# A change to a kernel

A Trainium2 kernel in raw Bass. Each change is traced through the code before it is run; then its result is given, and at the end why.

## The inputs

From the reference program:

~~~python
D_MODEL = 1024
BATCH = 1
SEQ = 128
DEPTH = 1
DEC_BATCH = 1
DEC_SEQ = 256
PAST_LEN = 128
GRID_W = 64
D_MIX = D_MODEL
D_RNN = D_MIX // 2
D_FOURIER = D_MIX - D_RNN
RNN_HEADS = 8
RNN_HEAD_DIM = D_RNN // RNN_HEADS
CONV_W = 4
CONV_LEFT = 2
RG_C = 8.0
FOURIER_GROUPS = 4
FOURIER_GROUP_DIM = D_FOURIER // FOURIER_GROUPS
D_IN = 2 * D_RNN + D_FOURIER
N_GROUPS = 4
EXPERTS_PER_GROUP = 4
N_EXPERTS = N_GROUPS * EXPERTS_PER_GROUP
TOP_K = 2
D_EXPERT = D_MODEL // 2
ALPHA = (2.0 * DEPTH) ** 0.25
BETA = (8.0 * DEPTH) ** -0.25
LN_EPS = 1e-5
N_MOD = 6
kernel_name = "hybrid_rglru_fnet_hmoe_flow_step"
~~~

The reference program's inputs, by name, type and shape:

~~~text
x_prompt: float32 [1, 128, 1024]
x_sample: float32 [1, 256, 1024]
state_rglru: float32 [1, 1, 2, 512]
c: float32 [1, 1024]
c_ctx: float32 [1024]
ln_in_g: float32 [1024]
ln_in_b: float32 [1024]
w_ada: float32 [1, 1024, 6144]
b_ada: float32 [1, 6144]
w_in: float32 [1, 1024, 1536]
conv_w: float32 [1, 4, 512]
conv_b: float32 [1, 512]
rg_wa: float32 [1, 2, 8, 64, 64]
rg_ba: float32 [1, 2, 512]
rg_wi: float32 [1, 2, 8, 64, 64]
rg_bi: float32 [1, 2, 512]
rg_lam: float32 [1, 2, 512]
fn_w: float32 [1, 4, 128, 128]
fn_b: float32 [1, 512]
w_out: float32 [1, 1024, 1024]
ln1_g: float32 [1, 1024]
ln1_b: float32 [1, 1024]
router_g_w: float32 [1, 1024, 4]
router_g_b: float32 [1, 4]
router_e_w: float32 [1, 1024, 16]
router_e_b: float32 [1, 16]
ex_w_gate: float32 [1, 16, 1024, 512]
ex_w_up: float32 [1, 16, 1024, 512]
ex_w_down: float32 [1, 16, 512, 1024]
ln2_g: float32 [1, 1024]
ln2_b: float32 [1, 1024]
~~~

## The kernel

This version passes the check below. Parts that the changes do not touch are left out, as marked.

~~~python
from contextlib import ExitStack
import numpy as np
import concourse.bass as bass
from concourse import mybir
F32 = mybir.dt.float32
F32R = mybir.dt.float32r
BF16 = mybir.dt.bfloat16
I32 = mybir.dt.int32
ALU = mybir.AluOpType
ACT = mybir.ActivationFunctionType
AX = mybir.AxisListType
P = 128
D = 1024
KD = D // P
SEQ = 128
LAT = 256
TOK = SEQ + LAT
NT = TOK // P
DR = D // 2
CR = DR // P
FG = 4
NE = 16
NG = 4
EPG = NE // NG
# ... lines 25 to 27 left out
ALPHA = 2.0 ** 0.25
LN_EPS = 1e-5
W = SEQ + 3 + LAT + 1
# ... lines 31 to 33 left out
XW = W + 3
UNIT = 4096
# ... lines 36 to 38 left out
HALF = P // 2
CAP = P
PASSES = TOK // CAP
NSLOT = 2 * TOK
HS = NSLOT // 2
XCOL = NSLOT + CAP
NU = 3 * NE
LAST = NE - 1
G2_AT = NE - 3
C_ID = 0
# ... lines 49 to 55 stand in the diff
F_CH, F_CTX, F_LAT = 0, 256, 384
F_TRI = F_LAT + 2 * LAT
NDFT = F_TRI + 2 * P
A_C, A_CTX, A_BADA, A_LNG, A_LNB, A_CW, A_CB, A_L1G, A_L1B, NA = 0, 8, 16, 64, 72, 80, 96, 100, 108, 116
B_BA, B_BI, B_LAM, B_ST, B_FB, NB = 0, 8, 16, 24, 32, 36
SH1, SC1, G1, SH2, SC2, G2 = range(6)
def constants():
    c = np.zeros((P, NCONST), np.float32)
    c[:, C_ID:C_ID + P] = np.eye(P)
    c[:, C_IOTA:C_IOTA + NSLOT] = np.arange(NSLOT)
    c[:, C_COD16:C_COD16 + NE] = NE - np.arange(NE)
    c[:, C_COD4:C_COD4 + NG] = NG - np.arange(NG)
    c[:, C_ROW] = np.arange(P) % HALF
    for pb in range(PASSES):
        c[:, C_ROW + 1 + pb] = np.arange(P) + pb * CAP
# ... lines 71 to 76 stand in the diff
    f = np.zeros((P, NDFT), np.float32)
    co, si = dft(P)
    f[:, 0:P], f[:, P:2 * P] = co, si
    f[:, F_TRI:F_TRI + P] = np.triu(np.ones((P, P)), 1)
# ... lines 81 to 90 left out
def build(nc, t):
    ctx = ExitStack()
    with ctx:
        def sem(name):
            return ctx.enter_context(nc.semaphore(name))
        def at(name, off, shape, dt=F32):
            return nc.alloc_sbuf_tensor_at(name, shape, dt, offset=off)
        base = (nc._sbuf_addr_for_side("left") + 31) // 32 * 32
        RB = UNIT * 4
        ring = [at(f"ring{s}", base + s * RB, [P, UNIT]) for s in range(RING)]
        o = base + RING * RB
        xn = at("xn", o, [P, NT, D])
        o += NT * D * 4
        place = [o]
        def keep(name, shape, dt=F32):
            n = int(np.prod(shape[1:])) * (2 if dt == BF16 else 4)
            n = (n + 31) // 32 * 32
            place[0] += n
            return at(name, place[0] - n, shape, dt)
        cst = keep("cst", [P, NCONST])
        tri_ones = keep("tri_ones", [P, 2, P], BF16)
        marks16 = keep("marks16", [P, NT, NE], BF16)
        before16 = keep("before16", [P, NT, NE], BF16)
        modT = keep("modT", [P, 6 * KD, 2])
        mrow = keep("mrow", [P, 512])
        cols = keep("cols", [P, NA + NB])
        cond = keep("cond", [P, KD, 2])
        cond32 = keep("cond32", [P, KD, 32])
        cmod = keep("cmod", [P, 2, KD, 2])
        bga = keep("bga", [P, 16])
        spl = keep("spl", [P, 6, 8])
        stat = keep("stat", [P, NT, 16])
        stin = keep("stin", [P, 16])
        small = keep("small", [P, 8])
        pw = keep("pw", [P, 2, NT])
        wk = keep("wk", [P, 2, NT])
        comb = keep("comb", [P, NT, NE])
        totoff = keep("totoff", [P, 2, NE])
# ... lines 129 to 135 stand in the diff
        rt = keep("rt", [P, 8, NT, NE])
        rs = keep("rs", [P, 12, NT])
        seltmp = at("seltmp", router0, [P, TOK])
        A0 = place[0]
        tts3 = at("tts3", A0 + 6144, [P, NT, D])
        tts = [tts3[:, i, :] for i in range(NT)]
        h2T = at("h2T", A0 + 18432, [P, KD, TOK])
# ... lines 143 to 149 stand in the diff
        Prow = at("Prow", A0 + 9216, [P, 2, TOK])
        selA = at("selA", A0 + 26624, [P, 2, HS])
        xTa = at("xTa", A0 + 12288, [P, KD // 2, XCOL])
        xTb = at("xTb", rows0, [P, KD // 2, XCOL])
        assert 12288 + KD // 2 * XCOL * 4 <= 26624 and KD // 2 * XCOL * 4 <= 16384
        xs = [at("xs0", A0 + 26624, [P, KD, CAP]), at("xs1", A0 + 30720, [P, KD, CAP])]
        sg = at("sg", A0 + 34816, [P, FE])
        hid = at("hid", A0 + 36864, [P, FE])
        hTs = at("hTs", A0 + 38912, [P, KF, CAP])
        selT = [at("selT0", A0 + 40960, [P, TOK], F32R), at("selT1", A0 + 70016, [P, TOK], F32R)]
        y12 = at("y12", A0 + 43008, [P, NT, D])
        yh = at("yh", A0, [P, D], F32R)
        yl = at("yl", A0 + 4096, [P, D], F32R)
        yh2 = at("yh2", A0 + 30720, [P, D], F32R)
        yl2 = at("yl2", A0 + 34816, [P, D], F32R)
        gsum = at("gsum", A0 + 26624, [P, D])
        ring.append(at("ring6", rows0 + 4 * D * 4, [P, UNIT]))
        g2r = at("g2r", rows0 + 4 * D * 4, [P, 2, D])
        ln2 = at("ln2", rows0 + 6 * D * 4, [P, 2, D])
# ... lines 169 to 176 stand in the diff
        dft = at("dft", o, [P, NDFT]); o += NDFT * 4
        maps = at("maps", o, [P, 2, FG * P]); o += 2 * FG * P * 4
        fnw = at("fnw", o, [P, FG, P]); o += FG * P * 4
        hfb = at("hfb", o, [P, 2, W]); o += 2 * W * 4
        nyq = at("nyq", o, [P, FG, HALF + P]); o += FG * (HALF + P) * 4
        assert o <= end
        rows = at("rows", rows0, [P, 8, D])
        o = A0
        gtmp = at("gtmp", o, [P, 3, 4, W])
        pos = at("pos", o, [P, 2, D])
        o += max(3 * 4 * W * 4, 2 * D * 4)
        xc = at("xc", o, [P, CR, W]); o += CR * W * 4
        xpad = at("xpad", o, [P, CR, XW + 1])
        fold = at("fold", o, [P, FG, TOK]); o += CR * (XW + 1) * 4
        lnin = at("lnin", o, [P, 2, D])
        wbd = at("wbd", o, [P, 16, P]); o += 16 * P * 4
        assert o <= B0, (o, B0)
        yfs = at("yfs", B0, [P, CR, TOK])
        assert CR * TOK * 4 <= 6272
        rowA = at("rowA", B0 + 2 * RB, [P, P])
        rowB = at("rowB", B0 + 2 * RB + P * 4, [P, P])
        PS = ctx.enter_context(nc.psum_tensor("PS", [P, 8, 512], F32))
        s = {n: sem(n) for n in (
            "const_in iota_in rowA_in rowB_in lnin_in wbd_in smallw_in ln1_in ln2_in rtr_in cols_ps "
            "cols_sb cond_done zeroed ln_xhat xT_ps xT_sb mrow_sb modT_ps mod_sb h_done win_ps win_sb "
            "conv_done gate_ps gate_act rec_v mult_done q_done ta_done sq_done scan_done gelu_t gelu_th "
# ... lines 203 to 209 stand in the diff
            "g2_ps g2_sb fin_done "
            "out_done var_done root_done").split()}
        pos_in = [sem(f"pos_in{i}") for i in range(NT - 1)]
        x_in = [sem(f"x_in{i}") for i in range(NT)]
# ... lines 214 to 235 left out
        GATE_AFTER = {4: 0, 5: 2, 9: 4, 10: 6}
        ADA = [(SH1, 0), (SC1, 0), (SH1, 1), (SC1, 1), (G1, 0), (G1, 1), (SH2, 0), (SH2, 1), (SC2, 0), (SC2, 1),
               (G2, 0), (G2, 1)]
# ... lines 239 to 245 stand in the diff
            t["ex_w_down"][0].rearrange("e (k p) n -> p e k n", p=P),
        ]
        ring_base = [sum(1 for u in range(NP1) if (u + 1) % RING == k) if k < RING else 0 for k in range(SLOTS)]
        def unit(e, j):
            if j < 2:
                return j if e == 0 else 3 * e - 1 + j
            return min(3 * e + 4, NU - 1)
        order = sorted((unit(e, j), e, j) for e in range(NE) for j in range(3))
# ... lines 254 to 257 left out
        def used(eng, v):
            need(eng, "unit_used", v + 1)
        def tokens_of(eng, e):
            return eng.value_load(cnt[0:1, 1 + e:2 + e], min_val=0, max_val=TOK)
        def fork(eng, n, few, many):
            with eng.If(n > HALF):
                many()
            with eng.Else():
                few()
        def most_of(eng):
            return eng.value_load(cnt[0:1, 0:1], min_val=0, max_val=TOK)
        def overflow(eng, most, body):
            with eng.If(most > CAP):
                with eng.Fori(1, PASSES) as pb:
                    with eng.If(most > pb * CAP):
                        with eng.Fori(0, NE) as e:
                            body(pb * NE + e - NE, pb, e)
# ... lines 275 to 283 left out
        def _(sp):
            for i in range(NT):
                tokens = t["x_prompt"][0] if i == 0 else t["x_sample"][0, (i - 1) * P:i * P]
                sp.dma_start(xn[:, i, :], tokens).then_inc(x_in[i], 16)
                if i > 0:
                    sp.dma_start(pos[:, i - 1, :], t["pos"][(i - 1) * P:i * P]).then_inc(pos_in[i - 1], 16)
            for u, (src, c0) in enumerate(p1_units):
                if u >= RING:
                    sp.wait_ge(s["p1_used"], used_before.get(u, u + 1 - RING))
# ... lines 293 to 301 left out
                if u == 12:
                    sp.dma_start(cst[:, C_IOTA:], t["const"][:, C_IOTA:]).then_inc(s["iota_in"], 16)
            for v, e, j in order:
                if v < RING:
                    sp.wait_ge(s["p1_used"], NP1 + 1 - RING + v)
                elif v < SLOTS:
                    sp.wait_ge(s["x1_done"], NT)
# ... lines 309 to 316 left out
            def again(k, pb, e):
                sp.wait_ge(s["ov_acc"], k * NT + 1)
                for j in range(3):
                    sp.dma_start(unit3(ring[j], D if j == 2 else 512),
                                 experts[j][:, bass.ds(e, 1)].rearrange("p a k n -> p (a k) n")).then_inc(s["ov_in"], 16)
            overflow(sp, most, again)
            for i in range(NT):
                sp.wait_ge(s["fin_done"], i + 1)
                dst = t["y_prompt"][0] if i == 0 else t["y_sample"][0, (i - 1) * P:i * P]
                sp.dma_start(dst, y12[:, i, :]).then_inc(s["out_done"], 16)
            sp.wait_ge(s["out_done"], 16 * NT)
        @block.scalar
        def _(act):
            n_step = [0]
            def root(n):
                i = n % NT
                act.wait_ge(s["var_done"], n + 1)
                act.activation(stat[:, i, 13:14], stat[:, i, 13:14], ACT.Sqrt).then_inc(s["root_done"], 1)
            def link(ins):
                n_step[0] += 1
                ins.then_inc(s["act_step"], 1)
                act.wait_ge(s["act_step"], n_step[0])
            act.dma_start(rowA[0:NA, :], t["colsA"]).then_inc(s["rowA_in"], 16)
            act.dma_start(cst[:, 0:C_IOTA], t["const"][:, 0:C_IOTA]).then_inc(s["const_in"], 16)
# ... lines 341 to 348 left out
            def ada_rows(n):
                act.wait_ge(s["p1_used"], ADA_COUNT[n])
                need(act, "modT_ps", n)
                act.copy(mrow[:, :], PS[:, ABANK[n], :]).then_inc(s["mrow_sb"], 1)
            def x_cols(i):
                if i == 0:
                    act.wait_ge(s["zeroed"], 3)
                for hf in range(2):
                    act.wait_ge(s["xT_ps"], 2 * i + hf + 1)
                    act.copy(hT[:, 4 * hf:4 * hf + 4, TC[i]:TC[i] + P],
# ... lines 359 to 368 left out
            def gate(it):
# ... lines 370 to 379 left out
                link(act.activation(tr, PS[:, 4, 0:W], ACT.Tanh, bias=bga[:, 4 * d + c:4 * d + c + 1], scale=0.5))
                act.activation(q_, PS[:, 5, 0:W], ACT.Tanh, bias=bga[:, 8 + 4 * d + c:9 + 4 * d + c], scale=0.5)\
# ... lines 382 to 390 left out
            for w in range(12):
                if w in GATE_WITHIN:
                    gate(GATE_WITHIN[w])
                if w % 4 == 3:
                    act.wait_ge(s["p1_used"], 5 + w // 4)
# ... lines 396 to 398 left out
                src = PS[:, w % 4, 0:W]
                if w < 4:
                    act.copy(xpad[:, c, 2:2 + W], src).then_inc(s["win_sb"], 1)
                elif w < 8:
                    act.copy(xf[:, c, :], src).then_inc(s["win_sb"], 1)
                else:
                    act.copy(gr[:, c, :], src).then_inc(s["win_sb"], 1)
# ... lines 406 to 409 left out
                if w == 8:
                    act.wait_ge(s["maps_ps"], 1)
                    act.copy(maps[:, :, :], PS[:, 6:8, :]).then_inc(s["maps_sb"], 1)
            def z_copy(g):
# ... lines 414 to 416 left out
                act.copy(Z[:, g % 2, :], PS[:, 6 + g % 2, 0:TOK]).then_inc(s["z_sb"], 1)
# ... lines 418 to 423 left out
            act.copy(tri_ones[:, :, :], dft[:, F_TRI:].rearrange("p (a n) -> p a n", n=P)).then_inc(s["tri_done"], 1)
            ada_rows(4)
            act.wait_ge(s["gelu_t"], CR)
# ... lines 427 to 429 left out
            act.wait_ge(s["yr_done"], CR)
            for r in range(6):
                act.wait_ge(s["row_ps"], r + 1)
                act.copy(rows[:, r, :], PS[:, 6:8, :].rearrange("p a n -> p (a n)")).then_inc(s["row_sb"], 1)
                if r == 1:
                    root(NT)
                if r == 0:
                    for k, n in enumerate(("ln1_g", "ln1_b")):
                        act.dma_start(rows[:, 6 + k, :], t[n].partition_broadcast(P)).then_inc(s["ln1_in"], 16)
            def h2_copies(i):
                act.wait_ge(s["h2T_ps"], i + 1)
                act.copy(h2T[:, :, i * P:(i + 1) * P], PS[:, 2 * i:2 * i + 2, :].rearrange("p a (k n) -> p (a k) n", n=P))\
                    .then_inc(s["h2T_sb"], 1)
            def h2_high(i):
                act.wait_ge(s["h2_done"], i + 1)
# ... lines 445 to 463 stand in the diff
                dst = (xTa if k < KD // 2 else xTb)[:, k % (KD // 2), h * HS:(h + 1) * HS]
                act.copy(dst, PS[:, 4 + n % 4, 0:HS]).then_inc(s["disp_sb"], 1)
            act.wait_ge(s["route_done"], 1)
            for n in range(KD):
                if n == 0:
                    act.wait_ge(s["h2lo"], NT)
                    act.wait_ge(s["lg_ps"], 1)
                x_out(n)
# ... lines 472 to 496 stand in the diff
                fork(act, counts[e],
                     lambda: act.activation(sg[:, 0:FE // 2], PS[:, 0, 0:FE // 2], ACT.Tanh, scale=0.5)
                     .then_inc(s["sg_done"], 1),
                     lambda: act.activation(sg[:, :], PS[:, 0, :], ACT.Tanh, scale=0.5).then_inc(s["sg_done"], 1))
            def hid_out(e):
                act.wait_ge(s["ht_ps"], e + 1)
                if e:
                    used(act, unit(e - 1, 2))
                fork(act, counts[e],
                     lambda: act.copy(hTs[:, 0:2, :], PS[:, 2, 0:2 * P].rearrange("p (c n) -> p c n", n=P))
                     .then_inc(s["hts_done"], 1),
                     lambda: act.copy(hTs[:, :, :], PS[:, 2, :].rearrange("p (c n) -> p c n", n=P))
                     .then_inc(s["hts_done"], 1))
            def y_out(e):
                used(act, unit(e, 2))
                if e < LAST:
                    need(act, "c_ps", NT * e)
                need(act, "yl_done", e)
                if e == 0:
                    act.wait_ge(s["disp_sb"], 2 * KD)
                dst = y_parts(e)[0]
# ... lines 518 to 524 stand in the diff
                if n == 0:
                    used(act, unit(NE - 2, 0))
                act.wait_ge(s["g2_ps"], n + 1)
                act.copy(g2r[:, n // 2, (n % 2) * 512:(n % 2 + 1) * 512], PS[:, 7, :]).then_inc(s["g2_sb"], 1)
            for e in range(NE):
                if e + 1 < NE:
# ... lines 531 to 536 left out
                if e + 2 < NE:
                    x_in(e + 2)
# ... lines 539 to 544 left out
            def again(k, pb, e):
                off = act.value_load(cnt[0:1, bass.ds(pb * NE + e + 1 + NE, 1)], min_val=0, max_val=NSLOT)
                act.wait_ge(s["ov_acc"], k * NT + 1)
                act.copy(xs[0][:, 0:KD // 2, :], xTa[:, :, bass.ds(off, CAP)])
                act.copy(xs[0][:, KD // 2:, :], xTb[:, :, bass.ds(off, CAP)]).then_inc(s["ov_xs"], 1)
# ... lines 550 to 552 left out
                act.copy(hTs[:, :, :], PS[:, 2, :].rearrange("p (c n) -> p c n", n=P)).then_inc(s["ov_hts"], 1)
                act.wait_ge(s["ov_y"], k + 1)
                act.copy(yh[:, :], PS[:, 3:5, :].rearrange("p a n -> p (a n)")).then_inc(s["ov_yh"], 1)
# ... lines 556 to 559 left out
        def _(dve):
# ... lines 561 to 565 left out
            def link(ins):
                step(ins)
                dve.wait_ge(s["dve_step"], n_step[0])
            def norm_var(x, st):
                step(dve.bn_stats(st[:, 0:6], x[:, 0:512]))
                link(dve.bn_stats(st[:, 6:12], x[:, 512:1024]))
                link(dve.bn_aggr(st[:, 12:14], st[:, 0:12].rearrange("p (a b) -> p a b", b=6)))
                dve.tensor_scalar(st[:, 13:14], st[:, 13:14], LN_EPS, None, ALU.add).then_inc(s["var_done"], 1)
# ... lines 574 to 577 left out
            def norm_stats(x, st):
                norm_var(x, st)
# ... lines 580 to 591 left out
            for i in range(NT):
                dve.wait_ge(x_in[i], 16)
                if i > 0:
                    dve.wait_ge(pos_in[i - 1], 16)
                    link(dve.tensor_tensor(xn[:, i, :], xn[:, i, :], pos[:, i - 1, :], ALU.add))
                norm_stats(xn[:, i, :], stat[:, i, :])
                dve.tensor_scalar(xn[:, i, :], xn[:, i, :], stat[:, i, 12:13], stat[:, i, 13:14],
# ... lines 599 to 615 left out
            def mod_out(n):
                c0 = ADA[n][0] * KD + 4 * ADA[n][1]
                dve.wait_ge(s["modT_ps"], next(g for g in ADA_GROUPS if g > n))
                dve.tensor_tensor(modT[:, c0:c0 + 4, :], PS[:, 7, 2 * c0:2 * c0 + 8].rearrange("p (n s) -> p n s", s=2),
                                  cols[:, A_BADA + c0:A_BADA + c0 + 4].unsqueeze(2).broadcast_to([P, 4, 2]),
                                  ALU.add).then_inc(s["mod_sb"], 1)
            def modulate(hf):
                mod_out(2 * hf)
                mod_out(2 * hf + 1)
                dve.wait_ge(s["mod_sb"], 2 * hf + 2)
# ... lines 626 to 644 left out
            for c in range(CR):
                dve.wait_ge(s["win_sb"], c + 1)
                for k in range(4):
# ... lines 648 to 654 left out
                    else:
                        dve.scalar_tensor_tensor(out=xc[:, c, :], in0=xpad[:, c, k:k + W], scalar=cw,
                                                 in1=xc[:, c, :], op0=ALU.mult, op1=ALU.add).then_inc(s["conv_done"], 1)
            def folds():
                dve.wait_ge(s["win_sb"], 8)
                dve.wait_ge(s["conv_done"], CR)
                dve.wait_ge(s["zeroed"], 4)
                for n, (c0, m) in enumerate(SEG):
# ... lines 663 to 667 left out
                    step(dve.tensor_copy(nyq[:, :, n * HALF:n * HALF + 1], xf[:, :, c0 + h:c0 + h + 1]))
# ... lines 669 to 677 left out
            def fourier_out(g):
                dve.wait_ge(s["f_ps"], g + 1)
                dve.tensor_scalar(yfs[:, g, :], PS[:, g, 0:TOK], cols[:, NA + B_FB + g:NA + B_FB + g + 1], None,
# ... lines 681 to 720 left out
            dve.wait_ge(s["p1_used"], 7)
            dve.wait_ge(s["gelu_th"], 1)
            for c in range(CR):
# ... lines 724 to 730 left out
                if c == 1:
                    mod_out(4)
                    mod_out(5)
            for n in range(6, 10):
                mod_out(n)
            dve.wait_ge(s["mod_sb"], 10)
# ... lines 737 to 745 left out
            for i in range(NT):
                link(dve.tensor_tensor(xn[:, i, :], xn[:, i, :], lnin[:, 0, :], ALU.mult))
                step(dve.tensor_tensor(xn[:, i, :], xn[:, i, :], lnin[:, 1, :], ALU.add))
            dve.wait_ge(s["row_sb"], 2)
            dve.wait_ge(s["dve_step"], n_step[0])
            def low_part(i):
                dve.wait_ge(s["h2hi"], i + 1)
# ... lines 753 to 767 stand in the diff
                step(dve.scalar_tensor_tensor(out=m, in0=x, scalar=stat[:, i, 12:13], in1=rows[:, 2 + q, :],
                                              op0=ALU.subtract, op1=ALU.mult))
                norm_root(stat[:, i, :])
                dve.scalar_tensor_tensor(out=m, in0=m, scalar=stat[:, i, 13:14], in1=rows[:, 4 + q, :],
                                         op0=ALU.mult, op1=ALU.add).then_inc(s["h2_done"], 1)
                dve.tensor_scalar(x, x, stat[:, i, 12:13], stat[:, i, 13:14], ALU.subtract, ALU.mult)\
                    .then_inc(s["x1n"], 1)
            low_part(0)
            low_part(1)
            dve.wait_ge(s["lg_ps"], 1)
            dve.wait_ge(s["rtr_in"], 64)
            link(dve.tensor_tensor(lg[:, :, :], PS[:, 0, 0:NT * 20].rearrange("p (i n) -> p i n", n=20),
                                   rb[:, :].unsqueeze(1).broadcast_to([P, NT, 20]), ALU.add))
            gl, el = lg[:, :, 0:NG], lg[:, :, NG:]
            def wide(v, n):
                return v.unsqueeze(2).broadcast_to([P, NT, n])
            def first_max(x, n, code, oh, mx, tmp):
                link(dve.tensor_reduce(mx, x, AX.X, ALU.max))
                link(dve.tensor_tensor(tmp, x, wide(mx, n), ALU.is_equal))
                cd = cst[:, code:code + n].unsqueeze(1).broadcast_to([P, NT, n])
# ... lines 788 to 792 left out
            og, oh1, oh2, asg = rt[:, 0, :, 0:NG], rt[:, 1], rt[:, 2], marks16[:, :, :]
            first_max(gl, NG, C_COD4, og, rs[:, 0, :], rt[:, 4, :, 0:NG])
            link(dve.tensor_tensor(rt[:, 5, :, 0:NG], gl, wide(rs[:, 0, :], NG), ALU.subtract))
            marks = og.unsqueeze(3).broadcast_to([P, NT, NG, EPG])
# ... lines 797 to 801 left out
            first_max(rt[:, 7], NE, C_COD16, oh1, rs[:, 1, :], rt[:, 4])
            link(dve.scalar_tensor_tensor(out=rt[:, 7], in0=oh1, scalar=-2e30, in1=rt[:, 7], op0=ALU.mult, op1=ALU.add))
            first_max(rt[:, 7], NE, C_COD16, oh2, rs[:, 2, :], rt[:, 4])
# ... lines 805 to 807 left out
            link(dve.tensor_tensor_scan(rt[:, 3].rearrange("p i e -> p (i e)"), cst[:, C_SEG:C_SEG + NT * NE],
# ... lines 809 to 812 left out
            place_ps = PS[:, 1, 0:NT * NE].rearrange("p (i e) -> p i e", e=NE)
            step(dve.tensor_tensor(rt[:, 3], place_ps, oh1, ALU.mult))
            step(dve.tensor_tensor(rt[:, 4], place_ps, oh2, ALU.mult))
            step(dve.tensor_copy(totoff[:, :, :], PS[:, 1, NT * NE:(NT + 2) * NE].rearrange("p (a e) -> p a e", e=NE)))
            dve.wait_ge(s["dve_step"], n_step[0] - 1)
            step(dve.tensor_reduce(pw[:, 0, :], rt[:, 3], AX.X, ALU.add))
# ... lines 819 to 826 stand in the diff
                dve.tensor_scalar(selA[:, m % 2, :], cst[:, C_IOTA + h * HS:C_IOTA + (h + 1) * HS], pw[:, 0, i:i + 1],
                                  None, ALU.is_equal).then_inc(s["selA_done"], 1)
            def pick2(m):
                h, i = m // NT, m % NT
                dve.wait_ge(s["selA_done"], m + 1)
# ... lines 832 to 834 left out
                dve.scalar_tensor_tensor(out=sel[:, i, h * HS:(h + 1) * HS], in0=cst[:, C_IOTA + h * HS:C_IOTA + (h + 1) * HS],
                                         scalar=pw[:, 1, i:i + 1], in1=selA[:, m % 2, :], op0=ALU.is_equal, op1=ALU.add)\
                    .then_inc(s["sel_done"], 1)
            dve.wait_ge(s["iota_in"], 16)
            pick(0)
# ... lines 840 to 845 stand in the diff
            step(dve.tensor_copy(cnt[:, 0:1], small[:, 0:1]))
            step(dve.tensor_copy(cnt[:, 1:1 + NE], tot))
            for pb in range(PASSES):
                step(dve.tensor_scalar(cnt[:, 1 + NE + pb * NE:1 + NE + (pb + 1) * NE], off, float(pb * CAP),
                                       float(NSLOT), ALU.add, ALU.min))
            dve.wait_ge(s["dve_step"], n_step[0])
            dve.nop().then_inc(s["route_done"], 1)
            for q in range(1 + PASSES):
                row = cst[:, C_ROW + q:C_ROW + q + 1]
                link(dve.tensor_scalar(io[:, q, :], off, row, 1.0, ALU.add, ALU.add))
                link(dve.scalar_tensor_tensor(out=io[:, q, :], in0=tot, scalar=row, in1=io[:, q, :], op0=ALU.is_gt,
                                              op1=ALU.mult))
                dve.tensor_scalar(io[:, q, :], io[:, q, :], -1.0, None, ALU.add).then_inc(s["io_done"], 1)
            dve.wait_ge(s["pos_pool"], 2)
            link(dve.tensor_reduce(rs[:, 6, :], rt[:, 6, :, 0:NG], AX.X, ALU.add))
# ... lines 861 to 864 left out
            step(dve.tensor_tensor(rt[:, 3], oh1, wide(wk[:, 0, :], NE), ALU.mult))
            link(dve.tensor_tensor(rt[:, 4], oh2, wide(wk[:, 1, :], NE), ALU.mult))
            dve.tensor_tensor(comb[:, :, :], rt[:, 3], rt[:, 4], ALU.add).then_inc(s["comb_done"], 1)
            counts = {}
            def silu(e):
                counts[e] = tokens_of(dve, e)
                dve.wait_ge(s["sg_done"], e + 1)
                fork(dve, counts[e],
# ... lines 873 to 877 left out
            def hidden(e):
                used(dve, unit(e, 1))
                dve.wait_ge(s["silu_done"], e + 1)
                need(dve, "ht_ps", e)
                fork(dve, counts[e],
# ... lines 883 to 887 left out
            def choose(e):
                if e == 0:
                    dve.wait_ge(s["io_done"], 1 + PASSES)
                    dve.wait_ge(s["prow_sb"], 1)
                    dve.wait_ge(s["comb_done"], 1)
                    dve.wait_ge(s["disp_sb"], 2 * KD)
# ... lines 894 to 901 left out
                fork(dve, counts[e], lambda: rows_of(0), lambda: rows_of(1))
            def y_low(e):
                dve.wait_ge(s["yh_done"], e + 1)
                high, low = y_parts(e)
                fork(dve, counts[e],
# ... lines 907 to 920 left out
            def settle(i):
# ... lines 922 to 926 left out
                step(dve.scalar_tensor_tensor(out=m, in0=xn[:, i, :], scalar=ALPHA, in1=m, op0=ALU.mult, op1=ALU.add))
# ... lines 928 to 963 left out
            def again(k, pb, e):
# ... lines 965 to 971 left out
                row = io[:, bass.ds(pb + 1, 1), bass.ds(e, 1)].rearrange("p a b -> p (a b)")
# ... lines 973 to 979 left out
                for i in range(NT):
                    dve.wait_ge(s["ov_c"], k * NT + i + 1)
                    dve.wait_ge(s["ov_acc"], k * NT + i + 1)
                    dve.scalar_tensor_tensor(out=gsum[:, :], in0=PS[:, 5:7, :].rearrange("p a n -> p (a n)"),
                                             scalar=comb[:, i, bass.ds(e, 1)], in1=g2r[:, 1 if i else 0, :],
# ... lines 985 to 988 left out
            def spread(i):
                st, m = stat[:, i, :], y12[:, i, :]
# ... lines 991 to 997 left out
            norm_var(y12[:, 0, :], stat[:, 0, :])
            norm_var(y12[:, 1, :], stat[:, 1, :])
            spread(0)
            norm_var(y12[:, 2, :], stat[:, 2, :])
# ... lines 1002 to 1004 left out
        def _(pool):
            n_step = [0]
            def link(ins):
                n_step[0] += 1
                ins.then_inc(s["pool_step"], 1)
                pool.wait_ge(s["pool_step"], n_step[0])
# ... lines 1011 to 1013 left out
            pool.memset(xpad[:, :, 2 + W:XW], 0.0)
            pool.memset(hT[:, :, SEQ:SEQ + 3], 0.0)
            pool.memset(hT[:, :, W - 1:W], 0.0).then_inc(s["zeroed"], 1)
# ... lines 1017 to 1019 left out
                g = gtmp[:, 1, it % 4]
                link(pool.tensor_scalar(g, g, 1.0, None, ALU.add))
                pool.tensor_tensor(g, g, xc[:, it // 2, :], ALU.mult).then_inc(s["q_done"], 1)
# ... lines 1023 to 1037 stand in the diff
            pool.wait_ge(s["lg_ps"], 1)
# ... lines 1039 to 1044 stand in the diff
            pe.wait_ge(s["const_in"], 16)
            pe.wait_ge(s["rowA_in"], 16)
            pe.transpose(PS[:, 0, 0:NA], rowA[0:NA, :], cst[0:NA, C_ID:C_ID + NA])
            pe.wait_ge(s["rowB_in"], 16)
            pe.transpose(PS[:, 0, NA:NA + NB], rowB[0:NB, :], cst[0:NB, C_ID:C_ID + NB]).then_inc(s["cols_ps"], 1)
            def ada_sums(n, u):
# ... lines 1051 to 1058 left out
                for k in range(KD):
                    j = k % 4
                    mm = pe.matmul(PS[32 * j:32 * j + 32, ABANK[n], :], cond32[:, k, :], w[:, k, :],
                                   start=(k < 4), stop=(k >= 4))
                mm.then_inc(s["p1_used"], 1)
            def ada_cols(n):
                c0 = ADA[n][0] * KD + 4 * ADA[n][1]
                if n in ADA_GROUPS:
                    pe.wait_ge(s["mod_sb"], n)
                pe.wait_ge(s["mrow_sb"], n + 1)
                for q in range(4):
                    mm = pe.matmul(PS[:, 7, 2 * (c0 + q):2 * (c0 + q) + 2], mrow[:, q * P:(q + 1) * P],
                                   cst[:, C_SUM:C_SUM + 2], start=True, stop=True)
                mm.then_inc(s["modT_ps"], 1)
            pe.wait_ge(s["cond_done"], 6)
            def x_cols(i):
# ... lines 1075 to 1077 left out
                for k in range(KD):
                    mm = pe.transpose(PS[:, 2 * i + k // 4, (k % 4) * P:(k % 4 + 1) * P], xn[:, i, k * P:(k + 1) * P], ident)
# ... lines 1080 to 1088 left out
            def gate(it):
# ... lines 1090 to 1096 left out
                for gi in range(2):
                    mm = pe.matmul(PS[:, 4 + gi, 0:W], wbd[:, 8 * gi + 4 * d + c, :], xc[:, c, :],
                                   start=True, stop=True)
                mm.then_inc(s["gate_ps"], 1)
            def project(w, ks):
# ... lines 1102 to 1109 left out
                for k in ks:
                    if w == 0:
                        pe.wait_ge(s["h_done"], k + 1)
                    mm = pe.matmul(PS[:, w % 4, 0:W], wt[:, k, (w % 4) * P:(w % 4 + 1) * P], hT[:, k, :],
# ... lines 1114 to 1116 left out
                if ks[-1] == KD - 1:
                    mm.then_inc(s["p1_used" if w % 4 == 3 else "win_ps"], 1)
            def chan_maps():
                pe.wait_ge(s["smallw_in"], 32)
                pe.wait_ge(s["mod_sb"], 4)
# ... lines 1122 to 1126 left out
            def chan_dft(g):
# ... lines 1128 to 1134 left out
                pe.matmul(PS[0:HALF, b, 0:P], fold[:, g, 0:HALF], co, start=True, stop=True)
                pe.matmul(PS[HALF:P, b, 0:P], fold[:, g, HALF:P], si, start=True, stop=False)
                pe.matmul(PS[HALF:P, b, 0:P], nyq[:, g, 0:HALF], co, start=False, stop=True)
                pe.matmul(PS[:, b, P:2 * P], fold[:, g, P:2 * P], co, start=True, stop=True)
                pe.matmul(PS[:, b, 2 * P:3 * P], fold[:, g, 2 * P:3 * P], si, start=True, stop=False)
                pe.matmul(PS[:, b, 2 * P:3 * P], nyq[:, g, HALF:], co, start=False, stop=True).then_inc(s["z_ps"], 1)
            def pos_dft(g):
# ... lines 1142 to 1144 left out
                for m in range(2):
                    mm = pe.matmul(PS[:, g, SEQ:TOK], z[:, (1 + m) * P:(2 + m) * P],
# ... lines 1147 to 1176 left out
            def row(r, j, q):
                if r > 0:
                    pe.wait_ge(s["row_sb"], r)
                else:
                    pe.wait_ge(s["mod_sb"], 10)
# ... lines 1182 to 1190 left out
            for i in range(NT):
                for h in range(2):
                    if i == 0:
                        p1_loaded(pe, 13 + h)
                    for n, c in enumerate((4, 5, 6, 7, 0, 1, 2, 3)):
                        x = mixT[:, c, i * P:(i + 1) * P] if c < CR else yfs[:, c - CR, i * P:(i + 1) * P]
                        if h == 0 and i == 0 and c < CR:
# ... lines 1198 to 1200 left out
                        if n == KD - 1 and i == NT - 1:
                            mm.then_inc(s["p1_used"], 1)
# ... lines 1203 to 1205 left out
                            row(n_row, *row_order[n_row])
                            n_row += 1
            def h2_cols(i):
                pe.wait_ge(s["h2_done"], i + 1)
# ... lines 1210 to 1228 stand in the diff
            ada_sums(10, 15)
            ada_sums(11, 16)
            ada_cols(10)
            pe.wait_ge(s["tri_done"], 1)
            pe.wait_ge(s["assign_done"], 2)
            for i in range(NT + 2):
                for j in range(min(i, NT - 1) + 1):
                    mm = pe.matmul(PS[:, 1, NE * i:NE * (i + 1)], tri_ones[:, 0 if j == i else 1, :],
                                   (before16 if i == NT + 1 else marks16)[:, j, :],
                                   start=(j == 0), stop=(i >= NT and j == NT - 1))
                if i < NT:
                    for j in range(NT):
                        mm = pe.matmul(PS[:, 1, NE * i:NE * (i + 1)], tri_ones[:, 1, :], before16[:, j, :],
# ... lines 1242 to 1244 left out
            def dispatch(n):
                h, k = n // KD, n % KD
                if n >= 4:
                    pe.wait_ge(s["disp_sb"], n - 3)
                for i in range(NT):
                    if k == 0:
                        pe.wait_ge(s["sel_done"], h * NT + i + 1)
                    for part in (h2H, h2L):
                        mm = pe.matmul(PS[:, 4 + n % 4, 0:HS], part[:, i, k * P:(k + 1) * P],
                                       sel[:, i, h * HS:(h + 1) * HS], start=(i == 0 and part is h2H),
                                       stop=(i == NT - 1 and part is h2L))
# ... lines 1256 to 1263 stand in the diff
            for q in range(2):
                for i in range(NT):
                    mm = pe.matmul(PS[:, 2 + q, i * P:(i + 1) * P], pw[:, q, i:i + 1].broadcast_to([P, P]), ident,
                                   start=True, stop=True)
            mm.then_inc(s["prow_ps"], 1)
            for n in range(KD, 2 * KD):
                dispatch(n)
            counts = {}
            def project_in(e, j):
                v = unit(e, j)
                if j == 0:
                    counts[e] = tokens_of(pe, e)
                    need(pe, "silu_done", e)
                    pe.wait_ge(s["xs_ready"], e + 1)
# ... lines 1278 to 1280 left out
                w, x = weights(v), xs[e % 2]
                def few():
                    for k in range(KD):
                        for h in range(2):
                            mm = pe.matmul(PS[HALF * h:HALF * (h + 1), j, 0:FE // 2], x[:, k, 0:HALF],
                                           w[:, k, h * (FE // 2):(h + 1) * (FE // 2)], start=(k == 0), stop=(k == KD - 1))
                    mm.then_inc(s["unit_used"], 1)
                def many():
                    for k in range(KD):
                        mm = pe.matmul(PS[:, j, :], x[:, k, :], w[:, k, :], start=(k == 0), stop=(k == KD - 1))
                    mm.then_inc(s["unit_used"], 1)
                fork(pe, counts[e], few, many)
            def turn(e):
                pe.wait_ge(s["hid_done"], e + 1)
                need(pe, "hts_done", e)
                if e == 0:
                    pe.wait_ge(s["prow_sb"], 1)
# ... lines 1298 to 1301 left out
                fork(pe, counts[e], lambda: tiles(2), lambda: tiles(4))
            def project_out(e):
                v = unit(e, 2)
# ... lines 1305 to 1309 left out
                def few():
                    for f in range(KF):
                        x = hTs[:, f % 2, HALF * (f // 2):HALF * (f // 2 + 1)]
                        for h in range(2):
                            mm = pe.matmul(PS[HALF * h:HALF * (h + 1), 3, :], x, w[:, f, h * 512:(h + 1) * 512],
                                           start=(f == 0), stop=(f == KF - 1))
                    mm.then_inc(s["unit_used"], 1)
                def many():
                    for f in range(KF):
                        for h in range(2):
                            mm = pe.matmul(PS[:, 3 + h, :], hTs[:, f, :], w[:, f, h * 512:(h + 1) * 512],
                                           start=(f == 0), stop=(f == KF - 1))
                    mm.then_inc(s["unit_used"], 1)
                fork(pe, counts[e], few, many)
            def combine(e, i):
# ... lines 1325 to 1330 left out
                elif e == LAST - 1:
                    if i == 0:
                        pe.wait_ge(s["hid_done"], NE)
# ... lines 1334 to 1340 left out
                def few():
                    for q, part in enumerate(parts):
                        for h in range(2):
                            mm = pe.matmul(PS[:, b + h, :], m[HALF * h:HALF * (h + 1), i * P:(i + 1) * P],
                                           part[HALF * h:HALF * (h + 1), 0:512], start=(q == 0), stop=(q == 1))
                    mm.then_inc(s["c_ps"], 1)
                def many():
                    for q, part in enumerate(parts):
                        for h in range(2):
                            mm = pe.matmul(PS[:, b + h, :], m[:, i * P:(i + 1) * P], part[:, h * 512:(h + 1) * 512],
                                           start=(q == 0), stop=(q == 1))
                    mm.then_inc(s["c_ps"], 1)
                fork(pe, counts[e], few, many)
# ... lines 1354 to 1445 left out
~~~

## The check

Each version is built for the chip and then run in the instruction-level simulator with its race detector on. The run must end, and the outputs must be finite and agree with the reference within bounds. A version can fail by a data race, a semaphore race, a deadlock, NaN or inf, wrong values, a read of memory that it has not written, or a refusal by the build. The simulator fills memory that was never written with NaN and refuses most reads of bytes that still belong to an earlier tile.

## Change 1, to the kernel above

~~~diff
--- before.py
+++ after.py
@@ -49,7 +49,8 @@
 C_COD16 = 128
 C_COD4 = C_COD16 + 16
 C_SUM = C_COD4 + 4
-C_ROW = C_SUM + 2
+C_LG = C_SUM + 2
+C_ROW = C_LG + NG + NE
 C_SEG = C_ROW + 4
 C_IOTA = C_SEG + 3 * NE
 NCONST = C_IOTA + NSLOT
@@ -71,6 +72,8 @@
     c[:, C_SEG:C_SEG + 3 * NE] = (np.arange(3 * NE) % NE != 0)
     for q in range(2):
         c[q::32, C_SUM + q] = 1
+    for q in range(NG + NE):
+        c[q::32, C_LG + q] = 1
     def dft(n):
         a = 2 * np.pi * (np.outer(np.arange(n), np.arange(n)) % n) / n
         return np.cos(a) / np.sqrt(n), np.sin(a) / np.sqrt(n)
@@ -129,7 +132,7 @@
         io = keep("io", [P, 1 + PASSES, NE])
         cnt = keep("cnt", [P, 1 + NE + PASSES * NE], I32)
         strow = keep("strow", [P, P])
-        wr = keep("wr", [P, KD, NG + NE])
+        wr = keep("wr", [P, KD, 32])
         rb = keep("rb", [P, NG + NE])
         lg = keep("lg", [P, NT, NG + NE])
         router0 = place[0]
@@ -143,7 +146,7 @@
         h2H = at("h2H", A0 + 30720, [P, NT, D], F32R)
         h2L = at("h2L", A0 + 43008, [P, NT, D], F32R)
         B0 = A0 + 39296
-        rows0 = A0 + 55680
+        rows0 = A0 + 55296
         end = rows0 + 8 * D * 4
         assert end <= base + nc.sbuf_bytes_remaining
         sel = at("sel", A0, [P, NT, NSLOT], F32R)
@@ -169,8 +172,9 @@
         hT = at("hT", B0, [P, KD, W])
         mixT = at("mixT", B0 + 6272, [P, CR, TOK])
         rtmp = at("rtmp", B0 + KD * W * 4, [P, 2, W])
-        assert KD * W * 4 + 2 * W * 4 <= RB and 6272 + CR * TOK * 4 <= KD * W * 4 and B0 + RB == rows0
-        o = B0 + RB
+        assert KD * W * 4 + 2 * W * 4 <= RB and 6272 + CR * TOK * 4 <= KD * W * 4
+        assert B0 + KD * W * 4 + 2 * W * 4 <= rows0
+        o = rows0
         gr = at("gr", o, [P, CR, W]); o += CR * W * 4
         xf = at("xf", o, [P, FG, W]); o += FG * W * 4
         Z = at("Z", o, [P, 2, TOK]); o += 2 * TOK * 4
@@ -203,7 +207,7 @@
             "gelu_done yr_done maps_ps maps_sb fold_done z_ps z_sb f_ps yf_sb row_ps row_sb mix_ps x1n "
             "x1_done h2_done mod2_done h2hi h2lo h2T_ps h2T_sb lg_ps assign_done rank_ps route_done "
             "pos_pool p1_used state_done st_ps st_row st_out tri_done dve_step act_step pool_step "
-            "pw_done selA_done sel_done prow_ps prow_sb disp_ps disp_sb tail0 io_done comb_done "
+            "pw_done selA_done sel_done prow_ps prow_sb disp_ps disp_sb tail0 lgp_ps lgp_sb wr_zero io_done comb_done "
             "unit_used xs_ready sg_done silu_done hid_done ht_ps hts_done yh_done yl_done selA2 selT_done "
             "c_ps acc_done main_done ov_in ov_xs ov_g ov_u ov_sg ov_silu ov_hid ov_ht ov_hts ov_y ov_yh "
             "ov_yl ov_selA ov_sel ov_c ov_part ov_acc "
@@ -239,7 +243,7 @@
         ADA_GROUPS = [2, 4, 6, 10, 12]
         ADA_UNIT = [0, 1, 3, 4, 7, 8, 9, 10, 11, 12, 15, 16]
         ADA_COUNT = [1, 2, 3, 4, 8, 9, 10, 11, 12, 13, 16, 17]
-        ABANK = [6, 6, 4, 6] + [5, 4] * 3 + [6, 6]
+        ABANK = [6, 6, 4, 6] + [5, 4] * 3 + [3, 3]
         experts = [
             t["ex_w_gate"][0].rearrange("e (k p) n -> p e k n", p=P),
             t["ex_w_up"][0].rearrange("e (k p) n -> p e k n", p=P),
@@ -445,19 +449,47 @@
                 if i == 0:
                     act.wait_ge(s["p1_used"], 15)
                 act.copy(h2H[:, i, :], tts[i]).then_inc(s["h2hi"], 1)
+            def logit_copies(i):
+                act.wait_ge(s["lgp_ps"], i + 1)
+                act.copy(mrow[:, i * P:(i + 1) * P], PS[:, 6, i * P:(i + 1) * P]).then_inc(s["lgp_sb"], 1)
             root(NT + 1)
             h2_copies(0)
             h2_copies(1)
+            act.wait_ge(s["modT_ps"], 10)
+            logit_copies(0)
+            logit_copies(1)
             root(NT + 2)
             h2_high(0)
             h2_high(1)
             h2_copies(2)
+            logit_copies(2)
+            act.wait_ge(s["lg_ps"], 1)
             ada_rows(10)
             h2_high(2)
             ada_rows(11)
             act.wait_ge(s["assign_done"], 1)
             act.activation(rt[:, 6, :, 0:NG], rt[:, 5, :, 0:NG], ACT.Exp).then_inc(s["pos_pool"], 1)
             act.activation(rs[:, 5, :], rs[:, 4, :], ACT.Exp).then_inc(s["pos_pool"], 1)
+            counts = {}
+            def x_in(e):
+                n = counts[e] = tokens_of(act, e)
+                off = act.value_load(cnt[0:1, 1 + NE + e:2 + NE + e], min_val=0, max_val=NSLOT)
+                dst = xs[e % 2]
+                if e == 0:
+                    act.wait_ge(s["disp_sb"], KD)
+                    act.wait_ge(s["sel_done"], 2 * NT)
+                    act.wait_ge(s["tail0"], 1)
+                if e == 1:
+                    act.wait_ge(s["disp_sb"], 2 * KD)
+                if e >= 2:
+                    used(act, unit(e - 2, 1))
+                def few():
+                    act.copy(dst[:, 0:KD // 2, 0:HALF], xTa[:, :, bass.ds(off, HALF)])
+                    act.copy(dst[:, KD // 2:, 0:HALF], xTb[:, :, bass.ds(off, HALF)]).then_inc(s["xs_ready"], 1)
+                def many():
+                    act.copy(dst[:, 0:KD // 2, :], xTa[:, :, bass.ds(off, CAP)])
+                    act.copy(dst[:, KD // 2:, :], xTb[:, :, bass.ds(off, CAP)]).then_inc(s["xs_ready"], 1)
+                fork(act, n, few, many)
             def x_out(n):
                 h, k = n // KD, n % KD
                 act.wait_ge(s["disp_ps"], n + 1)
@@ -472,25 +504,9 @@
             act.wait_ge(s["prow_ps"], 1)
             act.copy(Prow[:, :, :], PS[:, 2:4, 0:TOK]).then_inc(s["prow_sb"], 1)
             for n in range(KD, 2 * KD):
+                if n == KD + 1:
+                    x_in(0)
                 x_out(n)
-            counts = {}
-            def x_in(e):
-                n = counts[e] = tokens_of(act, e)
-                off = act.value_load(cnt[0:1, 1 + NE + e:2 + NE + e], min_val=0, max_val=NSLOT)
-                dst = xs[e % 2]
-                if e == 0:
-                    act.wait_ge(s["disp_sb"], 2 * KD)
-                    act.wait_ge(s["sel_done"], 2 * NT)
-                    act.wait_ge(s["tail0"], 1)
-                if e >= 2:
-                    used(act, unit(e - 2, 1))
-                def few():
-                    act.copy(dst[:, 0:KD // 2, 0:HALF], xTa[:, :, bass.ds(off, HALF)])
-                    act.copy(dst[:, KD // 2:, 0:HALF], xTb[:, :, bass.ds(off, HALF)]).then_inc(s["xs_ready"], 1)
-                def many():
-                    act.copy(dst[:, 0:KD // 2, :], xTa[:, :, bass.ds(off, CAP)])
-                    act.copy(dst[:, KD // 2:, :], xTb[:, :, bass.ds(off, CAP)]).then_inc(s["xs_ready"], 1)
-                fork(act, n, few, many)
             def gate_tanh(e):
                 used(act, unit(e, 0))
                 need(act, "hid_done", e)
@@ -518,7 +534,6 @@
                 fork(act, counts[e],
                      lambda: act.copy(dst[:, 0:512], PS[:, 3, :]).then_inc(s["yh_done"], 1),
                      lambda: act.copy(dst[:, :], PS[:, 3:5, :].rearrange("p a n -> p (a n)")).then_inc(s["yh_done"], 1))
-            x_in(0)
             x_in(1)
             gate_tanh(0)
             def g2_copy(n):
@@ -753,15 +768,24 @@
                 dve.wait_ge(s["h2_done"], i + 1)
                 dve.tensor_tensor(h2L[:, i, :], tts[i], h2H[:, i, :].bitcast(F32), ALU.subtract).then_inc(s["h2lo"], 1)
             for i in range(NT):
+                x, m = xn[:, i, :], tts[i]
+                mixed = PS[:, 2 * i:2 * i + 2, :].rearrange("p a n -> p (a n)")
                 if i < NT - 1:
                     dve.wait_ge(s["mix_ps"], i + 1)
+                    link(dve.tensor_tensor(m, mixed, rows[:, 1 if i else 0, :], ALU.mult))
+                    link(dve.scalar_tensor_tensor(out=x, in0=x, scalar=ALPHA, in1=m, op0=ALU.mult, op1=ALU.add))
+                    norm_var(x, stat[:, i, :])
                 else:
-                    dve.wait_ge(s["p1_used"], 15)
-                x, m = xn[:, i, :], tts[i]
-                link(dve.tensor_tensor(m, PS[:, 2 * i:2 * i + 2, :].rearrange("p a n -> p (a n)"),
-                                       rows[:, 1 if i else 0, :], ALU.mult))
-                link(dve.scalar_tensor_tensor(out=x, in0=x, scalar=ALPHA, in1=m, op0=ALU.mult, op1=ALU.add))
-                norm_var(x, stat[:, i, :])
+                    for h in range(2):
+                        to = slice(512 * h, 512 * (h + 1))
+                        dve.wait_ge(s["p1_used"], 14 + h)
+                        link(dve.tensor_tensor(m[:, to], mixed[:, to], rows[:, 1, to], ALU.mult))
+                        link(dve.scalar_tensor_tensor(out=x[:, to], in0=x[:, to], scalar=ALPHA, in1=m[:, to],
+                                                      op0=ALU.mult, op1=ALU.add))
+                        link(dve.bn_stats(stat[:, i, 6 * h:6 * h + 6], x[:, to]))
+                    link(dve.bn_aggr(stat[:, i, 12:14], stat[:, i, 0:12].rearrange("p (a b) -> p a b", b=6)))
+                    dve.tensor_scalar(stat[:, i, 13:14], stat[:, i, 13:14], LN_EPS, None, ALU.add)\
+                        .then_inc(s["var_done"], 1)
                 q = 1 if i else 0
                 if i == 0:
                     dve.wait_ge(s["row_sb"], 6)
@@ -819,8 +843,6 @@
             step(dve.tensor_reduce(pw[:, 1, :], rt[:, 4], AX.X, ALU.add))
             dve.wait_ge(s["dve_step"], n_step[0])
             dve.nop().then_inc(s["pw_done"], 1)
-            for n in range(10, 12):
-                mod_out(n)
             def pick(m):
                 h, i = m // NT, m % NT
                 need(dve, "sel_done", m - 1)
@@ -840,6 +862,9 @@
             for m in range(1, 2 * NT):
                 pick(m)
                 pick2(m - 1)
+                if m == NT:
+                    for n in range(10, 12):
+                        mod_out(n)
             pick2(2 * NT - 1)
             tot, off = totoff[:, 0, :], totoff[:, 1, :]
             link(dve.tensor_reduce(small[:, 0:1], tot, AX.X, ALU.max))
@@ -1023,15 +1048,11 @@
             pool.wait_ge(s["conv_done"], CR)
             for it in range(8):
                 q_item(it)
+            pool.memset(wr[:, :, NG + NE:], 0.0).then_inc(s["wr_zero"], 1)
             pool.dma_start(wr[:, :, 0:NG], t["router_g_w"][0].rearrange("(k p) n -> p k n", p=P)).then_inc(s["rtr_in"], 16)
-            pool.dma_start(wr[:, :, NG:], t["router_e_w"][0].rearrange("(k p) n -> p k n", p=P)).then_inc(s["rtr_in"], 16)
+            pool.dma_start(wr[:, :, NG:NG + NE], t["router_e_w"][0].rearrange("(k p) n -> p k n", p=P)).then_inc(s["rtr_in"], 16)
             pool.dma_start(rb[:, 0:NG], t["router_g_b"].partition_broadcast(P)).then_inc(s["rtr_in"], 16)
             pool.dma_start(rb[:, NG:], t["router_e_b"].partition_broadcast(P)).then_inc(s["rtr_in"], 16)
-            pool.wait_ge(s["ln1_in"], 32)
-            for i in range(NT):
-                pool.wait_ge(s["x1n"], i + 1)
-                link(pool.tensor_tensor(xn[:, i, :], xn[:, i, :], rows[:, 6, :], ALU.mult))
-                pool.tensor_tensor(xn[:, i, :], xn[:, i, :], rows[:, 7, :], ALU.add).then_inc(s["x1_done"], 1)
             pool.wait_ge(s["st_row"], 1)
             pool.dma_start(t["new_state"], strow[0:2 * CR, :]).then_inc(s["st_out"], 16)
             pool.wait_ge(s["st_out"], 16)
@@ -1039,6 +1060,12 @@
             pool.wait_ge(s["h2lo"], NT)
             pool.memset(xTa[:, :, NSLOT:], 0.0)
             pool.memset(xTb[:, :, NSLOT:], 0.0).then_inc(s["tail0"], 1)
+            pool.wait_ge(s["sel_done"], 2 * NT)
+            pool.wait_ge(s["ln1_in"], 32)
+            for i in range(NT):
+                pool.wait_ge(s["x1n"], i + 1)
+                link(pool.tensor_tensor(xn[:, i, :], xn[:, i, :], rows[:, 6, :], ALU.mult))
+                pool.tensor_tensor(xn[:, i, :], xn[:, i, :], rows[:, 7, :], ALU.add).then_inc(s["x1_done"], 1)
         @block.tensor
         def _(pe):
             ident = cst[:, C_ID:C_ID + P]
@@ -1210,19 +1237,28 @@
                 for k in range(KD):
                     mm = pe.transpose(PS[:, 2 * i + k // 4, (k % 4) * P:(k % 4 + 1) * P], tts[i][:, k * P:(k + 1) * P], ident)
                 mm.then_inc(s["h2T_ps"], 1)
-            def logits(i):
+            def logit_parts(i):
                 pe.wait_ge(s["h2T_sb"], i + 1)
                 for k in range(KD):
-                    mm = pe.matmul(PS[:, 0, 20 * i:20 * i + 20], h2T[:, k, i * P:(i + 1) * P], wr[:, k, :],
-                                   start=(k == 0), stop=(k == KD - 1))
-                return mm
+                    j = k % 4
+                    mm = pe.matmul(PS[32 * j:32 * j + 32, 6, i * P:(i + 1) * P], wr[:, k, :], h2T[:, k, i * P:(i + 1) * P],
+                                   start=(k < 4), stop=(k >= 4))
+                mm.then_inc(s["lgp_ps"], 1)
+            def logits(i):
+                pe.wait_ge(s["lgp_sb"], i + 1)
+                return pe.matmul(PS[:, 0, 20 * i:20 * i + 20], mrow[:, i * P:(i + 1) * P], cst[:, C_LG:C_LG + 20],
+                                 start=True, stop=True)
             pe.wait_ge(s["row_sb"], 6)
             h2_cols(0)
             h2_cols(1)
             pe.wait_ge(s["rtr_in"], 64)
+            pe.wait_ge(s["wr_zero"], 1)
+            logit_parts(0)
+            logit_parts(1)
             logits(0)
             logits(1)
             h2_cols(2)
+            logit_parts(2)
             logits(2).then_inc(s["lg_ps"], 1)
             pe.wait_ge(s["state_done"], 8)
             pe.transpose(PS[0:8, 2, 128:256], stin[:, 0:8], ident).then_inc(s["st_ps"], 1)
@@ -1256,8 +1292,9 @@
                 mm.then_inc(s["disp_ps"], 1)
             pe.wait_ge(s["h2hi"], NT)
             pe.wait_ge(s["h2lo"], NT)
-            pe.wait_ge(s["mod_sb"], 12)
             for n in range(KD):
+                if n == 3:
+                    pe.wait_ge(s["mod_sb"], 12)
                 dispatch(n)
             pe.wait_ge(s["pw_done"], 1)
             pe.wait_ge(s["st_row"], 1)
~~~

### Trace

1. The hunks in order.
- New constants `C_LG` (20 columns) and `c[q::32, C_LG + q] = 1`.
- `wr` widens from 20 to 32 columns, and `rows0` drops from A0+55680 to A0+55296. The first-phase buffers now start at `rows0`.
- New semaphores `lgp_ps`, `lgp_sb`, `wr_zero`. `ABANK` for n=10,11 goes from bank 6 to bank 3.
- ScalarE gets `logit_copies` from bank 6 into `mrow`, waits on `modT_ps` and `lg_ps`, and `x_in(0)` moved between the `x_out` calls.
- VectorE splits the last mix tile by halves and moves `mod_out(10)` and `mod_out(11)` to after m=3.
- GpSimd zeroes `wr[:, :, 20:]` and does the x1 work late.
- TensorE gets `logit_parts` into bank 6 and `logits` from `mrow`. The `mod_sb` wait moves to dispatch 3.

2. Constants and operands. `cst[:, C_LG + q]` holds ones at partitions q, q+32, q+64, q+96. The product of `mrow[:, i*P:(i+1)*P]` with these 20 columns sums the four quadrants, giving [128 tokens, 20]. `logit_parts` uses a 32-column stationary `wr[:, k, :]` and writes 32 partitions at 32j. For k=0..3 j is 0..3 with start, and for k=4..7 the same quadrants accumulate. Each start clears the bits of bank 6 in its quadrant, and the groups of earlier i are complete by then. The arithmetic holds.

3. Is `wr` fully written? The memset covers 20:32, and the DMAs cover 0:4 and 4:20. TensorE waits `rtr_in` 64 and `wr_zero` 1. Closed.

4. Space in bytes from A0. `hT` plus `rtmp` end at 39296+12416+3104=54816, below 55296. `h2L` ends at 43008+12288=55296, exactly at `rows0`. `xTb` ends at 55296+14336=69632, below `selT1` at 70016, which ends at 71552. `g2r` and ring6 start at 71680. The phase-one chain is `gr` 61504, `xf` 67712, `Z` 70784, `dft` 75392, `maps` 79488, `fnw` 81536, `hfb` 84640, `nyq` 87712, and the limit is 88064. Net growth of `end` is `wr` 384 plus `cst` 64 (970 to 990 floats, padded 3904 to 3968) less 384, so 64 bytes. Printed keeps sum to 13984. With six ring slots the end is at 98304+12288+13984+88064=212640 above base, against about 212992 usable. RING itself is in an unprinted line, but the sum fits if base is near zero.

5. Does `mrow` get overwritten too soon? ScalarE waits `modT_ps` 10 before the logit copies, so `ada_cols(9)` has finished reading it. `ada_rows(10)` follows `act.wait_ge(s["lg_ps"], 1)`, after all three `logits`. Closed on both sides.

6. Is there a deadlock around the logits? `logits(2)` needs `lgp_sb` 3, and `logit_copies(2)` stands before ScalarE's `lg_ps` wait. It needs `lgp_ps` 3 from `logit_parts(2)`, which needs `h2T_sb` 3 from `h2_copies(2)`. That chain advances. VectorE's `mod_out(10)` needs `modT_ps` 12. TensorE waits `mod_sb` 12 only at dispatch 3, while VectorE's m=1..3 shows no need for a dispatch in its printed lines. The place of `ada_cols(11)` is left out.

7. Bank 6 before the new use: rows 0..5 go to banks 6 and 7, and TensorE passes `pe.wait_ge(s["row_sb"], 6)`, so ScalarE has read them. Bank 3 for `ada_sums(10)`: its earlier reader is `h2_copies(1)`, and `logit_parts(1)` waited `h2T_sb` 2. Closed.

8. Is bank 6 held apart between TensorE and ScalarE during the logits? TensorE runs `logit_parts(0)`, `logit_parts(1)`, `logits(0)`. First part: columns 0:128 of bank 6, four quadrants, then `mm.then_inc(s["lgp_ps"], 1)` gives 1. Next, `logit_parts(1)` waits only `pe.wait_ge(s["h2T_sb"], i + 1)`, that is 2, and writes columns 128:256 of bank 6 in all four quadrants.
ScalarE runs `h2_copies(0)`, `h2_copies(1)`, the `modT_ps` 10 wait, then `act.wait_ge(s["lgp_ps"], i + 1)` with value 1 and reads `PS[:, 6, 0:128]` on all 128 partitions.

9. Could some wait order these two? `h2T_sb` 2 comes from `h2_copies(1)`, which ScalarE issues before the read, so it does not say that the read is done. `lgp_ps` 1 comes before the second part's matmuls. `lgp_sb` 1 is first waited for in `logits(0)`, after `logit_parts(1)` has been issued. `modT_ps` 10 is older than both. Nothing orders the read of tile 0 with the matmuls of tile 1. Columns are disjoint, but the Trainium skill's PSUM page says that two engines in one bank and quadrant collide even at different addresses, a read against a TensorE write included, and that they must be guarded by bank.

10. How likely is overlap in time? If part 0 finishes early, part 1 is released by the completion of `h2_copies(1)`, which also lets ScalarE go on to its read. If part 0 is late because of `rtr_in`, part 1 starts directly behind it while `lgp_ps` 1 releases ScalarE. Both cases put eight fp32 matmuls beside the copy. The kernel keeps this rule elsewhere: `if n in ADA_GROUPS: pe.wait_ge(s["mod_sb"], n)` holds back disjoint columns of bank 7, and dispatch 3, the first into bank 7, waits `mod_sb` 12.

11. Tiles 1 and 2 of the logits. `logit_parts(2)` follows `logits(1)`, which waited `lgp_sb` 2, so both copies are done. `logit_copies(1)` needs `lgp_ps` 2, and TensorE then touches bank 0 and banks 4 and 5 only. Only the first pair is open.

12. VectorE's split tile: bank 4 is read at `p1_used` 14 while TensorE fills bank 5, so the banks differ. `bn_stats` and `bn_aggr` are each linked. Closed.

13. `x_in(0)` early: it reads `xTa`/`xTb` from offset 0, at most columns 0:128, all from the first half, after `disp_sb` 8. `xs0` (26624 to 30720) overlaps `selA`, closed by `sel_done` 6, and ends where `h2H` begins. `x_in(1)` writes over `h2H` only after `disp_sb` 16. The late x1 work uses rows 6 and 7, outside `xTb`. Ring6 is held by `x1_done`.

14. Weighing: values, space and progress hold on the printed lines. The one fault is the unordered use of bank 6, present on every schedule as a missing order and likely a real overlap. The forecast is a PSUM bank conflict between `logit_parts(1)` and `logit_copies(0)`.

Verdict before the run: it fails with a data race (chance of passing: 10 in 100).

### Result

The version failed with a data race.

~~~text
PsumBankConflict: PSUM bank conflict (core 0): PE WRITE(PS) and the earlier Activation READ(PS) both use PSUM bank 6, partitions 0-31, and nothing orders them: the earlier instruction is Activation instruction #102 and engine PE is only synchronized with Activation instructions through #101.
Prior Instruction I-538 : ACT TensorCopy wait:S[lgp_ps]>=1 out=[dt.float32@mrow_61_set:[[512, 128], [1, 128]]] in=[dt.float32@PS_set+3072:[[4096, 128], [1, 128]]]  update:S[lgp_sb]++1
Current Instruction I-3903 :  PE Matmult wait:S[h2T_sb]>=2 out=[dt.float32@PS_set+3200:[[4096, 32], [1, 128]]] in=[dt.float32@h2T_85_set+128:[[3072, 128], [1, 128]], dt.float32@wr_78_set:[[256, 128], [1, 32]]] start_tensor_calc=True stop_tensor_calc=False tile_size=(128, 32) tile_position=(0, 0) 
Prior Instruction Traceback:
  File
~~~

## Trying a fix

Steps 8 and 9 found this. The prior Activation read is `logit_copies(0)`, released by `lgp_ps` 1; the current PE write, gated by `h2T_sb` 2, opens `logit_parts(1)`. Both use bank 6. A repair must put `lgp_sb` i before part i; the traceback is cut.

~~~diff
--- before.py
+++ after.py
@@ -1240,4 +1240,6 @@
             def logit_parts(i):
                 pe.wait_ge(s["h2T_sb"], i + 1)
+                if i:
+                    pe.wait_ge(s["lgp_sb"], i)
                 for k in range(KD):
                     j = k % 4
~~~

Part 1 now starts after `logit_copies(0)` has completed; part 2 already had its wait through `logits(1)`. No cycle arises: `logit_copies(0)` needs `h2T_ps` 2, `modT_ps` 10 and `lgp_ps` 1, all given by earlier TensorE work, since the first `row` waited for `mod_sb` 10. No count or space changes. The remaining risk is a later fault hidden by this one, around the early `x_in(0)`, bank 3 or the late x1 work, where some waits are left out. Chance of passing: 77 in 100.

The patched version passed the check.

The run confirms that the unordered pair in bank 6 is gone and that no hidden fault shows in the simulator; the patched version was not run on a chip. The patch cures the fault and keeps the change. It gives up the overlap of `logit_parts(1)` with `logit_copies(0)`, which a second bank could have allowed. The try's word "must" was too strong: a second bank for tile 1, or `logit_copies(0)` waiting for `lgp_ps` 2, could also have removed the unordered pair. For i=2 its wait repeats what `logits(1)` already waited for.

## Why change 1 failed

The deciding rule is on the Trainium skill's PSUM page: two engines in one bank and quadrant must be ordered, even at disjoint columns. Before the change the logits of all tiles went straight into bank 0, and VectorE read them only after `lg_ps`, so no read fell between two tiles.

A chip would be harmed when the accesses overlap: that page reports a raised `PSUM_COLLISION` and wrong data for colliding readers. Overlap here is likely, not run.

The trace in hindsight. Steps 8 and 9 decided it: they named the pair that the message reports and showed that `h2T_sb` 2, `lgp_ps` 1 and `modT_ps` 10 cannot order it. The space sum of 212640 adds up from its terms. It rested on an unprinted RING and on a guess at the base; the patched version keeps the same layout, so the build's acceptance of the space is settled. Step 6 left open the place of `ada_cols(11)` and some VectorE lines; the passing run shows no deadlock there. That run also met no fault in the early `x_in(0)` or the late x1 work.

To carry over. When a change brings two engines into the same PSUM bank and 32-partition quadrant, even at different columns, check that one engine's access waits for the other's to complete. An increment that the other engine made before its access does not order the two.
